# A change to a kernel

A Trainium2 kernel in raw Bass. Each change is traced through the code before it is run; then its result is given, and at the end why.

## The inputs

From the reference program:

~~~python
D_MODEL = 1024
BATCH = 1
SEQ = 256
DEPTH = 2
CONV_DIM = 512
CONV_WIDTH = 3
RET_HEADS = 4
RET_HEAD_DIM = 128
RET_DIM = RET_HEADS * RET_HEAD_DIM
GLA_HEADS = 4
GLA_KEY_HEAD_DIM = 64
GLA_VAL_HEAD_DIM = 128
GLA_KEY_DIM = GLA_HEADS * GLA_KEY_HEAD_DIM
GLA_VAL_DIM = GLA_HEADS * GLA_VAL_HEAD_DIM
GLA_GATE_RANK = 16
GLA_GATE_TAU = 16.0
N_BRANCHES = 3
CHUNK = 64
D_FF = (((8 * D_MODEL + 2) // 3 + 255) // 256) * 256
ROPE_BASE = 10000.0
EPS = 1e-6
IN_COLS = 3 * CONV_DIM + 4 * RET_DIM + 2 * GLA_KEY_DIM + 2 * GLA_VAL_DIM + GLA_GATE_RANK + N_BRANCHES * D_MODEL
GRID_W = 64
CTX_LEN = 256
CONV_K = 31
MLSTM_HEADS = 4
MLSTM_DIM = 1024
MLSTM_HEAD_DIM = MLSTM_DIM // MLSTM_HEADS
MLSTM_CHUNK = 64
M_INIT = -1e30
ATTN_HEADS = 8
ATTN_KV_HEADS = 2
ATTN_GROUP = ATTN_HEADS // ATTN_KV_HEADS
ATTN_HEAD_DIM = 64
ATTN_DIM = ATTN_HEADS * ATTN_HEAD_DIM
KV_DIM = ATTN_KV_HEADS * ATTN_HEAD_DIM
Q_BLOCK = 128
ROPE_THETA = 10000.0
D_FF_2 = 2816
FFN_CONV_K = 3
N_BRANCH = 3
def setup_inputs(seed=0):
    out = dict(first_inputs(seed))
    for name, value in second_inputs(seed + 1).items():
        if name != "x":
            out[name + "_2"] = value
    return out
def setup_inputs(seed=0):
    import zlib
    import numpy as np
    out = dict(_drawn_inputs(seed))
    spreads = {}
    factors = {'ada_b_2': 4.141,
     'norm1_w_2': 8.0,
     'norm2_w_2': 8.0,
     'branch_gate_b_2': 8.0,
     'conv_dw_b_2': 8.0,
     'conv_ln_w_2': 8.0,
     'conv_ln_b_2': 8.0,
     'mlstm_norm_w_2': 8.0,
     'q_norm_w_2': 8.0,
     'k_norm_w_2': 8.0,
     'ffn_conv_b_2': 8.0}
    for name, (base, spread) in spreads.items():
        noise = np.random.default_rng([zlib.crc32(name.encode()), seed]).standard_normal(out[name].shape)
        drawn = base * np.exp(spread * noise) if base else spread * noise
        out[name] = jnp.asarray(drawn.astype(out[name].dtype))
    for name, factor in factors.items():
        out[name] = (out[name] * factor).astype(out[name].dtype)
    return out
~~~

## The kernel

This version passes the check below. Parts that the changes do not touch are left out, as marked.

~~~python
import numpy as np
import concourse.bass as bass
from concourse import mybir
from concourse.alu_op_type import AluOpType as ALU
F32 = mybir.dt.float32
F32R = mybir.dt.float32r
I32 = mybir.dt.int32
ACT = mybir.ActivationFunctionType
AX_X = mybir.AxisListType.X
P = 128
D = 1024
KD = D // P
SEQ = 256
T2 = 2 * SEQ
X_PIECES = 4
CTX, LAT = (0, SEQ), (SEQ, T2)
DEPTH = 2
# ... lines 18 to 20 left out
GH, GK, GV = 4, 64, 128
GTAU = 16.0
RANK = 16
FF = 2816
NFF = FF // P
# ... lines 26 to 36 left out
RAW, SPLIT = 3, 4
MODS = 6
ADA_LAYER = MODS * KD
ADA_UNITS = DEPTH * ADA_LAYER
ADA_SLOTS = 6
ADA_COLS = D // 4
GATES = list(range(3 * KD))
POST1, MID1, PRE1 = 3 * KD, 3 * KD + 1, 3 * KD + 2
FFNS = list(range(3 * KD + 3, 3 * KD + 3 + NFF))
POST2, MID2, PRE2 = FFNS[-1] + 1, FFNS[-1] + 2, FFNS[-1] + 3
N_PLACES = PRE2 + 1
def spread(n, places):
    out = [0] * N_PLACES
    for i in range(n):
        out[places[i * len(places) // n]] += 1
    return out
def ada_places(l):
    counts = spread(14 if l < DEPTH - 1 else 17, GATES[2:])
    for place, n in ((POST1, 3), (MID1, 5), (PRE1, 6)):
        counts[place] += n
    for place, n in enumerate(spread(12 if l < DEPTH - 1 else 17, FFNS[:NFF - 4])):
        counts[place] += n
    if l < DEPTH - 1:
        counts[POST2] += 3
        counts[MID2] += 5
    assert sum(counts) == ADA_LAYER
    at, n = [], l * ADA_LAYER
    for more in counts:
        at.append(list(range(n, n + more)))
        n += more
    return at
ADA_AT = [ada_places(_l) for _l in range(DEPTH)]
ROWS_AT, TURN_AT, MOD_AT = {}, {}, {}
for _l in range(DEPTH):
# ... lines 71 to 79 left out
        self.name, self.array, self.layer, self.rows, self.cols = name, array, layer, rows, cols
# ... lines 81 to 87 left out
    def put(name, array, layer, cols, rows=None):
        out.append(Tile(name, array, layer, full if rows is None else rows, cols))
# ... lines 90 to 230 left out
TILES = stream_tiles()
# ... lines 232 to 238 left out
    def put(block):
        nonlocal n
        blocks[n // UNIT, :, n % UNIT, :block.shape[1]] = block
        n += 1
# ... lines 243 to 260 left out
    at, out = 0, {}
    def put(name, n):
        nonlocal at
        out[name] = (at, n)
        at += n
# ... lines 266 to 295 left out
    for key, (at, n) in VEC.items():
# ... lines 297 to 359 left out
class Expect:
    def __init__(self, engine):
        self.engine, self.seen = engine, {}
    def need(self, sem, more=1):
        self.seen[sem.name] = self.seen.get(sem.name, 0) + more
        self.engine.wait_ge(sem, self.seen[sem.name])
    def later(self, sem, more):
        self.seen[sem.name] = self.seen.get(sem.name, 0) + more
        return self.seen[sem.name]
class Chain:
    def __init__(self, engine, sem):
        self.engine, self.sem, self.n = engine, sem, 0
    def do(self, instruction):
        instruction.then_inc(self.sem, 1)
        self.n += 1
# ... lines 375 to 383 stand in the diff
            self.first_block.append(block)
            n = 1
# ... lines 386 to 391 stand in the diff
        for i, t in enumerate(TILES):
            b0, b1 = self.first_block[i], self.first_block[i] + t.k * t.wide
            for u in range(b0 // UNIT, (b1 - 1) // UNIT + 1):
                last = UNIT * (u + 1) - 1
                if b0 <= last < b1:
                    if t.wide == 2 or last == b1 - 1:
                        self.free[u] = ("tile", self.first_out[i] + self.outs[i])
                    else:
# ... lines 400 to 405 stand in the diff
        if t.array == "w_in" or t.array in ("w_branch_a", "w_branch_b", "w_branch_c", "w_out") or t.name in ("ffu", "ffd"):
            tile_of.setdefault((t.layer, t.name), []).append(i)
    def unit_after(i):
        return (PLACE.first_block[i] + TILES[i].k * TILES[i].wide - 1) // UNIT - 1
    order = [(n - RAW - SPLIT, 0, n) for n in range(N_UNITS)]
    for l in range(DEPTH):
        def at(place):
            if place in GATES:
                return unit_after(tile_of[l, "branch"][place])
            if place < FFNS[0]:
# ... lines 416 to 425 left out
def mixer_stack_kernel(nc, stream, vectors, consts, decay, gla_masks, positions, x_in, ctx_in, out):
    names = set()
    class Region:
        def __init__(self, start, size):
            self.at, self.end = start, start + size
        def put(self, name, shape, dtype=F32):
            size = 4 * int(np.prod(shape[1:]))
            size += -size % 32
            assert self.at + size <= self.end, (name, self.at + size - self.end)
            assert name not in names
            names.add(name)
            t = nc.alloc_sbuf_tensor_at(name, shape, dtype, offset=self.at)
            self.at += size
            return t
        def view(self):
            return Region(self.at, self.end - self.at)
        def part(self, size):
            self.at += size
            assert self.at <= self.end
            return Region(self.at - size, size)
# ... lines 446 to 467 left out
    mix = R1.view().put("mix", [P, KD, T2])
# ... lines 469 to 480 left out
    r = R0.view()
    rq_raw = r.put("rq_raw", [P, RH, 2, SEQ])
# ... lines 483 to 496 stand in the diff
    pos_i = r.put("pos_i", [P, SEQ], I32)
    ang = r.put("ang", [P, SEQ])
# ... lines 499 to 503 left out
    silu_r, silu_g = spare_hi[:, 0:RH, 0:SEQ], spare_hi[:, RH:RH + GH, 0:SEQ]
    conv_in = spare_lo[:, 0:6, 0:SEQ].rearrange("p (b j) n -> p b j n", b=2)
    conv_y = spare_lo[:, 6:8, 0:SEQ]
    ada_raw = [spare_lo[:, 0:4, 0:SEQ], spare_lo[:, 4:8, 0:SEQ], mix[:, 0:4, 0:SEQ], mix[:, 4:8, 0:SEQ],
               spare_hi[:, 0:4, 0:SEQ], spare_hi[:, 4:8, 0:SEQ]]
    ada_rows = zrow[:, 0:ADA_COLS]
    r = RY.view()
    y1_hi = r.put("y1_hi", [P, 12, SEQ], F32R)
    y1_lo = r.put("y1_lo", [P, 12, SEQ], F32R)
# ... lines 513 to 518 left out
    hid_hi = r.put("hid_hi", [P, NFF, SEQ], F32R)
    hid_lo = r.put("hid_lo", [P, NFF, SEQ], F32R)
# ... lines 521 to 567 left out
    hid2_lo = r.put("hid2_lo", [P, FF_HALF, T2], F32R)
    def c_(name):
        return cst[:, CONST[name][0]:CONST[name][0] + CONST[name][1]]
# ... lines 571 to 576 stand in the diff
        return p_sb[:, 0, :] if j % 2 else sd[:, :]
# ... lines 578 to 584 stand in the diff
    ada_loaded = [sem(f"ada_loaded{i}") for i in range(ADA_SLOTS)]
    ada_used = sem("ada_used")
    ada_rows_out = sem("ada_rows_out")
    ada_turned = sem("ada_turned")
    mod_ready = sem("mod_ready")
# ... lines 590 to 592 left out
    tile_done = sem("tile_done")
    tile_out = sem("tile_out")
    x_loaded = [sem(f"x_loaded{i}") for i in range(X_PIECES)]
    ctx_loaded, vec_loaded, ones_loaded, cst_loaded, tables_loaded, stored = [
        sem(n) for n in ("ctx_loaded", "vec_loaded", "ones_loaded", "cst_loaded", "tables_loaded", "stored")]
    trig_args, trig_done = [
        sem(n) for n in ("trig_args", "trig_done")]
    eps_ready, half_ready, silu_c_ready = [
        sem(n) for n in ("eps_ready", "half_ready", "silu_c_ready")]
# ... lines 602 to 604 left out
        sem(n) for n in ("sq_ready", "stat_ready", "std_ready")]
    norm_rows, hi_done, h_ready = [
        sem(n) for n in ("norm_rows", "hi_done", "h_ready")]
    rot_done, qk_ready = [
        sem(n) for n in ("rot_done", "qk_ready")]
    score_done, ret_a_ready, ret_o_done, ret_o_out = [
        sem(n) for n in ("score_done", "ret_a_ready", "ret_o_done", "ret_o_out")]
    logit_done, logit_out, logit_ln = [
        sem(n) for n in ("logit_done", "logit_out", "logit_ln")]
    lev_diff, lev_exp, lev_rows, lev_done, lev_taken = [
        sem(n) for n in ("lev_diff", "lev_exp", "lev_rows", "lev_done", "lev_taken")]
    gla_o_done, gla_o_out = [
        sem(n) for n in ("gla_o_done", "gla_o_out")]
    conv_used = sem("conv_used")
    mean_done, centred = [
# ... lines 620 to 629 stand in the diff
        sem(n) for n in ("aq_scaled", "aq_rot", "aq_ready")]
    av_turned, av_out = [
        sem(n) for n in ("av_turned", "av_out")]
    a_score, a_neg, a_exp, a_prob = [
        sem(n) for n in ("a_score", "a_neg", "a_exp", "a_prob")]
    a_turned, a_pt, a_o_done, a_o_hi, a_o_out = [
        sem(n) for n in ("a_turned", "a_pt", "a_o_done", "a_o_hi", "a_o_out")]
    mg_turned, pre_ready, lsg_ln, lsg_ready = [
        sem(n) for n in ("mg_turned", "pre_ready", "lsg_ln", "lsg_ready")]
    fsum_done, gcol_ready, rows_turned, rows_ready = [
        sem(n) for n in ("fsum_done", "gcol_ready", "rows_turned", "rows_ready")]
    m_score, m_score_out, mx_done = [
        sem(n) for n in ("m_score", "m_score_out", "mx_done")]
    w_arg, w_exp, w_ready, m_acc = [
        sem(n) for n in ("w_arg", "w_exp", "w_ready", "m_acc")]
    em_in, em_out, m_taken, head_done = [
        sem(n) for n in ("em_in", "em_out", "m_taken", "head_done")]
    merge2_used = sem("merge2_used")
    up_zero, fc_rows, fc_gate = [
        sem(n) for n in ("up_zero", "fc_rows", "fc_gate")]
    ff2_rows, ff2_hi, ff2_ready = [
        sem(n) for n in ("ff2_rows", "ff2_hi", "ff2_ready")]
    dve_chain, act_chain = [
        sem(n) for n in ("dve_chain", "act_chain")]
# ... lines 654 to 666 left out
    with nc.Block() as block:
        @block.sync
        def _(sp):
# ... lines 670 to 679 left out
            def load_modulation(unit):
# ... lines 681 to 683 left out
                else:
                    sp.wait_ge(y_rows, 2 * RH * l + (RH if slot < ADA_SLOTS - 1 else 2 * RH))
                    sp.wait_ge(gla_o_out, GH * (l + 1))
# ... lines 687 to 700 left out
            for k in range(KD):
                sp.wait_ge(x_ready, 4 * DEPTH * KD - KD + k + 1)
# ... lines 703 to 717 left out
        def _(pe):
            E = Expect(pe)
            at = {"tile": 0, "unit": -1, "stat": 0, "rows": 0}
            def wait_unit(u):
                if u > at["unit"]:
# ... lines 723 to 732 stand in the diff
                    for k in range(t.k):
                        wait_unit((b + k) // UNIT)
                        slot, i = (b + k) // UNIT % SPLIT, (b + k) % UNIT
                        wh, wl = w_hi[:, slot, i * P:(i + 1) * P], w_lo[:, slot, i * P:(i + 1) * P]
# ... lines 737 to 743 stand in the diff
                        if k == t.k - 1:
                            last.then_inc(tile_done, 1)
                        elif i == UNIT - 1:
                            last.then_inc(unit_used, 1)
                    at["tile"] += 1
            def values(first, count=1):
                for _ in range(count):
                    t, n, b = TILES[at["tile"]], PLACE.first_out[at["tile"]], PLACE.first_block[at["tile"]]
                    for i in range(PLACE.outs[at["tile"]]):
                        acc = bank_of(n + i)[:, 0:2 * P]
# ... lines 754 to 761 left out
                        last.then_inc(tile_done, 1)
                    at["tile"] += 1
            def row_sum(i, n, row, c0, c1, weights=ones):
# ... lines 765 to 769 left out
                last = nc.tensor.matmul(STAT[:, c0:c1], weights, row, start=i == 0, stop=i == n - 1)
# ... lines 771 to 777 left out
            def projected(x_hi, x_lo, c0, c1, cols, fresh):
                product(x_hi, x_lo, c0, c1, KD, fresh=fresh)
# ... lines 780 to 802 stand in the diff
                    modulation_unit(unit)
                if (l, place) in TURN_AT:
                    turn_modulation(TURN_AT[l, place])
            pe.wait_ge(ones_loaded, 16)
            c0, c1 = LAT
            for l in range(DEPTH):
                norm_sums(c0, c1)
                if l:
                    modulation_at(l - 1, PRE2)
                pe.wait_ge(cst_loaded, 16)
                outs = {}
                for step, i in MIX1:
# ... lines 815 to 819 left out
                    elif step == "diag" or step == "take":
# ... lines 821 to 823 left out
                        else:
                            pe.wait_ge(tile_out, outs["g"])
                            if l:
                                turn_modulation(MODS * l - 1)
                        for h in range(GH):
# ... lines 829 to 831 left out
                            bank = X[1 + h % 2]
# ... lines 833 to 847 left out
                    elif step == "rot":
                        pe.wait_ge(tile_out, outs["r", i])
# ... lines 850 to 864 left out
                    elif step == "mix":
                        pe.wait_ge(tile_out, outs["rv"])
# ... lines 867 to 878 left out
                    elif step == "gout":
                        E.need(lev_taken)
                        pe.wait_ge(tile_out, outs["gv"])
                        for h in range(GH):
                            if h:
                                pe.wait_ge(gla_o_out, GH * l + h)
# ... lines 885 to 887 left out
                            nc.tensor.matmul(o[:, P:SEQ], gv[:, 1, h * P:(h + 1) * P], g_acc[:, h, 2, :],
                                             start=False, stop=True).then_inc(gla_o_done, 1)
# ... lines 890 to 895 stand in the diff
                        product(h_hi, h_lo, c0, c1)
                        product(y1_hi[:, 4 * b:4 * b + 4, :], y1_lo[:, 4 * b:4 * b + 4, :], 0, SEQ)
# ... lines 898 to 904 stand in the diff
                norm_sums(c0, c1)
                modulation_at(l, PRE1)
# ... lines 907 to 913 stand in the diff
            for l in range(DEPTH):
                c0 = 0 if l < DEPTH - 1 else SEQ
# ... lines 916 to 918 left out
                steps, before = att_steps(l), att_before(l)
                outs = {}
                for step, i in mixer2(l):
                    if step in ("c", "mq", "mo"):
                        product(h_hi, h_lo, c0, T2, 2, fresh=h_ready if (step, i) == ("c", 0) else None)
                    elif step in ("q", "gate"):
# ... lines 925 to 931 left out
                    elif step == "branch":
# ... lines 933 to 935 left out
                        late = (y_ready, (0, 0, KD - 2)[b]) if f == 0 and b != 1 else None
# ... lines 937 to 947 left out
                    elif step == "vturn":
                        pe.wait_ge(tile_out, outs["v", 0])
# ... lines 950 to 952 left out
                    elif step == "gturn":
                        pe.wait_ge(tile_out, outs["mg", 0])
# ... lines 955 to 973 left out
                    elif step == "att":
# ... lines 975 to 978 left out
                        if i < len(steps):
                            q, j, g, keys = steps[i]
                            rows = slice(AD * g, AD * g + AD)
                            if i >= 2:
                                pe.wait_ge(a_exp, before + i - 1)
# ... lines 984 to 992 left out
                        if i >= 2:
                            q, j, g, keys = steps[i - 2]
                            E.need(a_pt)
                            if g == 0 and i > 2:
                                pe.wait_ge(a_o_out, (before + i - 2) // 2)
# ... lines 998 to 1020 left out
                    elif step == "mscore":
# ... lines 1022 to 1026 left out
                        pe.wait_ge(tile_out, outs["mk", i])
# ... lines 1028 to 1046 left out
                    elif step == "acc":
                        h, d, n = i
                        n_head = l * MH + h
                        if n == 0 and d == 0:
                            pe.wait_ge(tile_out, outs["mv", h])
# ... lines 1052 to 1056 left out
                        for j in range(3):
                            acc = X[3] if j == 0 else X[j - 1]
# ... lines 1059 to 1076 left out
        def _(act):
# ... lines 1078 to 1080 left out
            def split_through(u):
                while at["unit"] <= min(u, N_UNITS - 1):
                    n = at["unit"]
                    act.wait_ge(raw_loaded[n % RAW], 16 * (n // RAW + 1))
                    if n >= SPLIT:
                        kind, count = PLACE.free[n - SPLIT]
                        act.wait_ge(tile_done if kind == "tile" else unit_used, count)
                    nc.scalar.activation(w_hi[:, n % SPLIT, :], raw[:, n % RAW, :], ACT.Copy).then_inc(hi_ready, 1)
                    at["unit"] += 1
            def next_tile():
                i = at["tile"]
                first, t = PLACE.first_block[i], TILES[i]
                last = (first + t.k * t.wide - 1) // UNIT
                split_through(first // UNIT + SPLIT - 1 if t.wide == 2 else last + SPLIT - 1)
                at["tile"] += 1
                return PLACE.first_out[i]
# ... lines 1097 to 1103 stand in the diff
            def take_values(dst, v):
# ... lines 1105 to 1111 stand in the diff
            def squares_of_x(c0, c1, updated=True):
                for k in range(KD):
# ... lines 1114 to 1118 left out
            def root(c0, c1, n, dst=sd):
                nc.scalar.preload_act_table(ACT.Sqrt)
                E.need(stat_ready)
                nc.scalar.activation(dst[:, c0:c1], STAT[:, c0:c1], ACT.Sqrt, bias=eps[:, 0:1], scale=1.0 / n)\
                    .then_inc(std_ready, 1)
            def split_norm(c0, c1):
                for k in range(KD):
                    E.need(norm_rows)
                    nc.scalar.activation(h_hi[:, k, c0:c1], work[:, k, c0:c1], ACT.Copy).then_inc(hi_done, 1)
            def split_shifted(n, l, c0):
                for k in range(KD):
                    E.need(norm_rows)
                    for i in range(c0 // SEQ, 2):
                        part = slice(i * SEQ, (i + 1) * SEQ)
# ... lines 1133 to 1135 left out
            def take_rows(x0, x1):
                c0, c1 = LAT
                for f in range(KD + 1):
                    if f < KD:
                        take(mix[:, f, c0:c1], x0, x1)
                    if f:
                        act.wait_ge(tile_out, E.seen[tile_done.name] - (f < KD))
# ... lines 1143 to 1152 left out
            for l in range(DEPTH):
# ... lines 1154 to 1157 left out
                def split_y(b, rows):
                    E.need(y_rows)
                    nc.scalar.activation(y1_hi[:, b, :], rows, ACT.Copy).then_inc(y_hi_done, 1)
                def square_heads(o, i):
                    nc.scalar.activation(o_sq[:, i, :], o[:, 2 * i:2 * i + 2, :], ACT.Square).then_inc(sq_ready, 1)
                for step, i in MIX1:
# ... lines 1164 to 1212 left out
                    elif step == "mix":
                        E.need(ret_o_done)
                        nc.scalar.activation(o_ret[:, i, :], X[4][:, 0:SEQ], ACT.Copy).then_inc(ret_o_out, 1)
                    elif step == "gout":
                        for h in range(GH):
                            E.need(gla_o_done)
                            nc.scalar.activation(o_gla[:, h, :], X[4][:, 0:SEQ], ACT.Copy).then_inc(gla_o_out, 1)
                    elif step == "norm":
                        E.need(centred)
                        square_heads(o_ret, i)
                        root(0, T2, RD)
                    elif step == "split":
                        for j in range(2):
# ... lines 1226 to 1238 stand in the diff
                            for j in range(2, RH):
                                split_y(4 + j, o_ret[:, j, :])
# ... lines 1241 to 1249 left out
                take_rows(0, SEQ)
                root(c0, c1, D)
# ... lines 1252 to 1265 stand in the diff
            act.wait_ge(ctx_loaded, 16)
            act.wait_ge(half_ready, 1)
            for l in range(DEPTH):
                c0 = 0 if l < DEPTH - 1 else SEQ
# ... lines 1270 to 1274 left out
                steps, before = att_steps(l), att_before(l)
                outs = {}
                for step, i in mixer2(l):
# ... lines 1278 to 1314 left out
                    elif step == "qsq":
                        a = c0 if i < AG else 0
                        act.wait_ge(tile_out, outs["q", i] if i < AG else outs["k", 0])
# ... lines 1318 to 1333 left out
                    elif step == "att":
# ... lines 1335 to 1340 left out
                        if 1 <= i <= len(steps):
                            keys, b = steps[i - 1][3], (i - 1) % 2
                            E.need(a_turned)
                            if i > 2:
                                act.wait_ge(a_o_done, before + i - 2)
                            nc.scalar.activation(pt_sb[:, b, 0:keys], X[2 + b][:, 0:keys], ACT.Copy).then_inc(a_pt, 1)
                        if i >= 2 and steps[i - 2][2] == 1:
                            q, j, _, _ = steps[i - 2]
                            act.wait_ge(a_o_done, before + i - 1)
# ... lines 1350 to 1364 left out
                    elif (step, i) == ("ln", 3):
                        C.settle()
                        for t in range(4):
                            nc.scalar.activation(y2_hi[:, t, cols], cy[:, t, cols], ACT.Copy).then_inc(y_hi_done, 1)
                    elif step == "mscore":
                        for t in range(4):
                            E.need(m_score)
                            nc.scalar.activation(s_sb[:, t, cols], X[t % 2][:, cols], ACT.Copy).then_inc(m_score_out, 1)
                    elif step == "em":
# ... lines 1374 to 1377 left out
                        nc.scalar.activation(em[:, cols], X[4][:, cols], ACT.Exp, scale=-1.0).then_inc(em_out, 1)
                    elif step == "warg":
# ... lines 1380 to 1383 left out
                        nc.scalar.activation(w, w, ACT.Exp, scale=-1.0).then_inc(w_exp, 1)
# ... lines 1385 to 1395 left out
                act.wait_ge(tile_done, outs["gate", (2, KD - 1)])
                for f in range(KD):
                    E.need(merged_rows)
                    nc.scalar.activation(h_hi[:, f, cols], mix[:, f, cols], ACT.Copy).then_inc(merged_hi, 1)
# ... lines 1400 to 1404 left out
                for half in range(2):
                    n0 = NFF * l + FF_HALF * half
                    for t in range(FF_HALF + 2):
# ... lines 1408 to 1412 left out
                        if 1 <= t <= FF_HALF:
                            E.need(fc_rows)
                            g = fc[:, (t - 1) % 2, 1, cols]
                            nc.scalar.activation(g, g, ACT.Silu).then_inc(fc_gate, 1)
                        if t >= 2:
                            E.need(ff2_rows)
                            nc.scalar.activation(hid2_hi[:, t - 2, cols], fh[:, t % 2, cols], ACT.Copy).then_inc(ff2_hi, 1)
                    take_update(c0, T2, half == 1 and l < DEPTH - 1)
        @block.vector
        def _(dve):
# ... lines 1423 to 1425 left out
            MUL, ADD, SUB = ALU.mult, ALU.add, ALU.subtract
# ... lines 1427 to 1452 left out
            def add_normed(name, l):
# ... lines 1454 to 1458 left out
                written = []
# ... lines 1460 to 1468 left out
            def rotation_angles():
# ... lines 1470 to 1476 left out
                for dst, quarter in ((ang2, 0.25), (ang, 0.0)):
# ... lines 1478 to 1481 left out
                    src = ang
                    for part in TURN:
                        C.do(V.scalar_tensor_tensor(dst[:, :], turns[:, :], -float(part), src[:, :], MUL, ADD))
                        C.settle()
                        src = dst
                    if quarter:
                        C.do(V.tensor_scalar(dst[:, :], dst[:, :], float(np.pi / 2), None, ADD))
                        C.settle()
                    last = V.tensor_scalar(dst[:, :], dst[:, :], 3.1415925, -3.1415925, ALU.min, ALU.max)
                    if quarter:
                        C.do(last)
# ... lines 1493 to 1503 stand in the diff
            def modulation_at(l, place):
                if (l, place) in MOD_AT:
                    add_modulation(MOD_AT[l, place])
                if (l, place) in ROWS_AT:
                    take_modulation(ROWS_AT[l, place])
# ... lines 1509 to 1512 left out
            for l in range(DEPTH):
# ... lines 1514 to 1522 left out
                def head_norm(o, i, name):
# ... lines 1524 to 1528 left out
                    for h in (2 * i, 2 * i + 1):
                        gate = (silu_r if o is o_ret else silu_g)[:, h, :]
                        V.tensor_tensor(o[:, h, :], o[:, h, :], gate, MUL).then_inc(y_rows, 1)
# ... lines 1532 to 1537 left out
                for step, i in MIX1:
# ... lines 1539 to 1557 left out
                    elif step == "rot":
                        dve.wait_ge(tile_out, outs["r", i])
# ... lines 1560 to 1568 left out
                        V.tensor_tensor(rqk[:, i, :, :], rqk[:, i, :, :], rq_raw[:, i, :, :], ADD).then_inc(qk_ready, 1)
# ... lines 1570 to 1607 left out
                    elif step == "conv":
                        if i == 0:
                            C.do(V.memset(zrow[:, 0:2], 0.0))
                        dve.wait_ge(tile_out, outs["c", i])
# ... lines 1612 to 1622 left out
                        V.tensor_copy(y1_hi[:, i, :], y).then_inc(conv_used, 1)
# ... lines 1624 to 1629 left out
                    elif step == "mean":
                        for j in range(2):
                            E.need(mean_done)
                            two = o_ret[:, 2 * j:2 * j + 2, :]
                            V.scalar_tensor_tensor(two, X[3 * j][:, :].rearrange("p (a n) -> p a n", a=2), -1.0 / RD, two,
                                                   MUL, ADD).then_inc(centred, 1)
                        due = E.seen[mean_done.name]
                        dve.wait_ge(centred, due)
                    elif step == "norm":
                        dve.wait_ge(tile_out, outs["rg"])
                        head_norm(o_ret, i, "ret_gn_w")
                    elif step == "split":
# ... lines 1642 to 1654 stand in the diff
                                head_norm(o_gla, f // 2, "gla_gn_w")
# ... lines 1656 to 1690 stand in the diff
                inverse_root(c0, T2)
                streams = [(i, slice(i * SEQ, (i + 1) * SEQ)) for i in range(c0 // SEQ, 2)]
                for k in range(KD + 2):
                    if k < KD:
                        for i, part in streams:
                            last = V.scalar_tensor_tensor(work[:, k, part], xs[:, k, part], gain[:, n, k, i:i + 1],
                                                          sd[:, part], MUL, MUL)
# ... lines 1698 to 1705 left out
            def add_gated(part_of_mod, l, c0, signal, next_norm):
                for f in range(KD):
                    E.need(tile_out)
                    for i in range(c0 // SEQ, 2):
                        part = slice(i * SEQ, (i + 1) * SEQ)
# ... lines 1711 to 1737 left out
            for l in range(DEPTH):
# ... lines 1739 to 1752 left out
                steps, before = att_steps(l), att_before(l)
                outs = {}
                COUNT = {"c": 2, "q": 1, "k": 1, "v": 1, "mg": 1, "mq": 2, "mk": 2, "mv": 4, "mo": 2, "gate": 1, "branch": 1}
                for step, i in mixer2(l):
                    if step in COUNT:
                        outs[step, i] = E.later(tile_out, COUNT[step])
                    elif step == "glu":
                        for j in range(2):
                            dve.wait_ge(tile_out, outs["c", i + j])
                            V.scalar_tensor_tensor(z2[:, j, first:2, PAD:PAD + SEQ], by_stream(cin[:, j, 1, cols]), 1.0,
                                                   by_stream(cin[:, j, 0, cols]), ADD, MUL).then_inc(cin_used, 1)
# ... lines 1764 to 1787 left out
                    elif step == "qrot":
# ... lines 1789 to 1794 left out
                        V.tensor_tensor(x, x, a_rot[:, :], ADD).then_inc(aq_ready, 1)
# ... lines 1796 to 1834 left out
                    elif step == "att":
# ... lines 1836 to 1848 left out
                        if i >= 2 and steps[i - 2][2] == 1:
                            q, j, _, _ = steps[i - 2]
                            E.need(a_o_hi)
                            V.tensor_tensor(y2_lo[:, 4 + j, q * P:(q + 1) * P], X[4][:, 0:P],
                                            y2_hi[:, 4 + j, q * P:(q + 1) * P], SUB).then_inc(a_o_out, 1)
                    elif (step, i) == ("ln", 0):
# ... lines 1855 to 1858 left out
                        last.then_inc(centred, 1)
                        dve.wait_ge(centred, 2 * DEPTH + l + 1)
# ... lines 1861 to 1869 left out
                    elif step == "merge":
                        b, f = i
                        dve.wait_ge(tile_out, outs["branch", i])
                        g, y = gate_rows(b, f)[:, cols], branch_sb[:, f % 2, cols]
                        if b == 0:
                            V.scalar_tensor_tensor(mix[:, f, cols], g, 1.0, y, ADD, MUL).then_inc(merge2_used, 1)
# ... lines 1876 to 1879 left out
                        V.tensor_tensor(mix[:, f, cols], mix[:, f, cols], y, ADD).then_inc(merge2_used, 1)
                        if b == 2:
                            dve.wait_ge(merge2_used, KD * (3 * l + b) + f + 1)
                            dve.sem_inc(merged_rows, 1)
# ... lines 1884 to 1932 left out
                    elif step == "hout":
                        dve.wait_ge(tile_out, outs["mo", i])
# ... lines 1935 to 1950 left out
                for f in range(KD):
                    E.need(merged_hi)
                    V.tensor_tensor(h_lo[:, f, cols], mix[:, f, cols], h_hi[:, f, cols], SUB).then_inc(merged_ready, 1)
                add_gated(2, l, c0, True, True)
                norm2(1, l, c0)
                dve.wait_ge(h_ready, KD * (DEPTH * 2 + 2 * l + 2))
# ... lines 1957 to 2016 left out
~~~

## The check

Each version is built for the chip and then run in the instruction-level simulator with its race detector on. The run must end, and the outputs must be finite and agree with the reference within bounds. A version can fail by a data race, a semaphore race, a deadlock, NaN or inf, wrong values, a read of memory that it has not written, or a refusal by the build. The simulator fills memory that was never written with NaN and refuses most reads of bytes that still belong to an earlier tile.

## Change 1, to the kernel above

~~~diff
--- before.py
+++ after.py
@@ -375,9 +375,15 @@
         return self.n
     def settle(self, n=None):
         self.engine.wait_ge(self.sem, self.n if n is None else n)
+MIXER_BANKS, OPEN_BANKS = [0, 1], [0, 1, 3, 6, 7]
+def banks_for(t):
+    if t.array in ("w_branch_a", "w_branch_b", "w_branch_c", "w_out", "w_ffn_gate", "w_ffn_up", "w_ffn_down"):
+        return OPEN_BANKS
+    return OPEN_BANKS if (t.array, t.name) == ("w_in", "gate") else MIXER_BANKS
 class Place:
     def __init__(self):
         self.first_out, self.first_block, self.outs = [], [], []
+        self.bank, self.before, last_out = [], [], {}
         out = block = 0
         for t in TILES:
             self.first_out.append(out)
@@ -386,6 +392,12 @@
             if t.wide == 2:
                 n = 2 if t.array == "w_in" else T2 // P
             self.outs.append(n)
+            pool = banks_for(t)
+            for i in range(out, out + n):
+                at = pool[(pool.index(self.bank[-1]) + 1) % len(pool)] if i and self.bank[-1] in pool else pool[0]
+                self.bank.append(at)
+                self.before.append(last_out.get(at, 0))
+                last_out[at] = i + 1
             out += n
             block += t.k * t.wide
         self.free, ends = [None] * N_UNITS, 0
@@ -400,6 +412,8 @@
                         ends += 1
                         self.free[u] = ("unit", ends)
 PLACE = Place()
+GATES_AT = [next(i for i, t in enumerate(TILES) if (t.array, t.name, t.layer) == ("w_in", "gate", l)) for l in range(DEPTH)]
+FFN_AT = [next(i for i, t in enumerate(TILES) if (t.name, t.layer) == ("ffg", l)) for l in range(DEPTH)]
 def load_order():
     tile_of = {}
     for i, t in enumerate(TILES):
@@ -483,14 +497,10 @@
     rqk = r.put("rqk", [P, RH, 2, SEQ])
     r = R0.view()
     gate1 = r.put("gate1", [P, 2, SEQ])
-    branch1 = r.put("branch1", [P, 2, SEQ])
-    prod1 = r.put("prod1", [P, 2, SEQ])
-    r.part(2 * 1024)
+    r.part(2 * 4 * 2 * SEQ + 2 * 1024)
     o_sq = r.put("o_sq", [P, 2, 2 * SEQ])
     r = R0.view()
     ff_g = r.put("ff_g", [P, 2, SEQ])
-    ff_u = r.put("ff_u", [P, 2, SEQ])
-    ff_p = r.put("ff_p", [P, 2, SEQ])
     r = R1.view()
     g_acc = r.put("g_acc", [P, GH, 3, P])
     g_cum = r.put("g_cum", [P, 2, SEQ])
@@ -571,6 +581,8 @@
     def v_(name, l, i=0, n=1):
         return vec[:, VEC[name, l][0] + i:VEC[name, l][0] + i + n]
     ident, ones = c_("ident"), c_("ones")
+    def turned_at(part):
+        return X[4][:, 0:2 * P] if part == MODS - 1 else X[1 + part % 2][:, 2 * P:4 * P]
     def query_squares(j):
         return pt_sb[:, 0, :] if j % 2 else a_sq[:, :]
     def query_roots(j):
@@ -578,7 +590,7 @@
     def gate_rows(b, f):
         return wgt[:, f, :] if b == 0 and f < EARLY else gate_sb[:, f % 2, :]
     banks = [nc.alloc_psum_tensor(f"bank{i}", [P, T2], F32) for i in range(8)]
-    LIN, STAT, X = banks[0:2], banks[2], banks[3:8]
+    STAT, X = banks[2], banks[3:8]
     def sem(name):
         return nc.alloc_semaphore(name)
     raw_loaded = [sem(f"raw_loaded{i}") for i in range(RAW)]
@@ -620,10 +632,10 @@
         sem(n) for n in ("mean_done", "centred")]
     y_rows, y_hi_done, y_ready = [
         sem(n) for n in ("y_rows", "y_hi_done", "y_ready")]
-    merge_used, merged_rows, merged_hi, merged_ready = [
-        sem(n) for n in ("merge_used", "merged_rows", "merged_hi", "merged_ready")]
-    ff_rows, ff_hi, ff_ready = [
-        sem(n) for n in ("ff_rows", "ff_hi", "ff_ready")]
+    gate_out, merged_rows, merged_hi, merged_ready = [
+        sem(n) for n in ("gate_out", "merged_rows", "merged_hi", "merged_ready")]
+    ff_gate, ff_rows, ff_hi = [
+        sem(n) for n in ("ff_gate", "ff_rows", "ff_hi")]
     cin_used, cy_ready, ln_rows = [
         sem(n) for n in ("cin_used", "cy_ready", "ln_rows")]
     aq_scaled, aq_rot, aq_ready = [
@@ -723,10 +735,10 @@
                     pe.wait_ge(lo_ready, u + 1)
                     at["unit"] = u
             def bank_of(n):
-                if n >= len(LIN):
-                    pe.wait_ge(tile_out, n - len(LIN) + 1)
-                return LIN[n % len(LIN)]
-            def product(x_hi, x_lo, c0, c1, count=1, fresh=None, late=None):
+                if PLACE.before[n]:
+                    pe.wait_ge(tile_out, PLACE.before[n])
+                return banks[PLACE.bank[n]]
+            def product(x_hi, x_lo, c0, c1, count=1, fresh=None, late=None, more=1):
                 for i_tile in range(count):
                     t, n, b = TILES[at["tile"]], PLACE.first_out[at["tile"]], PLACE.first_block[at["tile"]]
                     acc = bank_of(n)[:, c0:c1]
@@ -737,7 +749,7 @@
                         if late and late[1] == k:
                             E.need(late[0])
                         if fresh and i_tile == 0:
-                            E.need(fresh)
+                            E.need(fresh, more)
                         nc.tensor.matmul(acc, wh, x_hi[:, k, c0:c1], start=k == 0, stop=False)
                         nc.tensor.matmul(acc, wh, x_lo[:, k, c0:c1], start=False, stop=False)
                         last = nc.tensor.matmul(acc, wl, x_hi[:, k, c0:c1], start=False, stop=k == t.k - 1)
@@ -780,23 +792,20 @@
                 row_sum(0, 1, work[:, 0, cols[0]:cols[1]], *cols)
             def modulation_unit(unit):
                 part, k, slot = unit // KD, unit % KD, unit % ADA_SLOTS
-                acc = X[1 + part % 3]
+                acc = X[1 + part % 2]
                 pe.wait_ge(ada_loaded[slot], 16 * (unit // ADA_SLOTS + 1))
                 if unit == 0:
                     pe.wait_ge(silu_c_ready, 1)
-                if k == 0 and part >= 3:
-                    pe.wait_ge(ada_rows_out, part - 2)
+                if k == 0 and part >= 2:
+                    pe.wait_ge(mod_ready, part - 1)
                 for j in range(4):
                     last = nc.tensor.matmul(acc[32 * j:32 * j + 2, 0:ADA_COLS], silu_c[:, k, :], ada_raw[slot][:, j, :],
                                             start=k == 0, stop=k == KD - 1)
                 last.then_inc(ada_used, 1)
             def turn_modulation(part):
                 pe.wait_ge(ada_rows_out, part + 1)
-                pe.wait_ge(gla_o_out, GH * (part // MODS + 1))
-                if part:
-                    pe.wait_ge(mod_ready, part)
                 for j in range(2):
-                    last = nc.tensor.transpose(X[4][:, j * P:(j + 1) * P], ada_rows[:, j * P:(j + 1) * P], ident)
+                    last = nc.tensor.transpose(turned_at(part)[:, j * P:(j + 1) * P], ada_rows[:, j * P:(j + 1) * P], ident)
                 last.then_inc(ada_turned, 1)
             def modulation_at(l, place):
                 for unit in ADA_AT[l][place]:
@@ -890,6 +899,8 @@
                     elif step == "norm":
                         row_sum(0, 1, o_sq[:, i, :], 0, T2)
                     outs[step] = outs[step, i] = PLACE.first_out[at["tile"]]
+                pe.wait_ge(centred, 2 * (l + 1))
+                pe.wait_ge(gla_o_out, GH * (l + 1))
                 for b in range(3):
                     E.need(y_ready)
                     for f in range(KD):
@@ -898,7 +909,8 @@
                         if b == 0 and f in (1, 3):
                             row_sum(0, 1, o_sq[:, f // 2, :], 0, T2)
                         modulation_at(l, KD * b + f)
-                product(y1_hi, y1_lo, 0, SEQ, KD, fresh=merged_ready)
+                E.seen[tile_out.name] = PLACE.first_out[GATES_AT[l] + 4 * KD]
+                product(y1_hi, y1_lo, 0, SEQ, KD, fresh=tile_out, more=2)
                 modulation_at(l, POST1)
                 row_sum(0, 1, work[:, 0, c0:c1], c0, c1)
                 modulation_at(l, MID1)
@@ -907,7 +919,8 @@
                 for t in range(NFF):
                     product(h_hi, h_lo, c0, c1, 2, fresh=None if t else h_ready)
                     modulation_at(l, FFNS[t])
-                product(hid_hi, hid_lo, 0, SEQ, KD, fresh=ff_ready)
+                E.seen[tile_out.name] = PLACE.first_out[FFN_AT[l]]
+                product(hid_hi, hid_lo, 0, SEQ, KD, fresh=tile_out, more=2)
                 modulation_at(l, POST2)
                 row_sum(0, 1, work[:, 0, c0:c1], c0, c1)
                 modulation_at(l, MID2)
@@ -1097,7 +1110,7 @@
             def take(dst, c0, c1, func=ACT.Copy, scale=1.0, bias=0.0):
                 n = next_tile()
                 E.need(tile_done)
-                src = LIN[n % len(LIN)][:dst.shape[0], c0:c1]
+                src = banks[PLACE.bank[n]][:dst.shape[0], c0:c1]
                 if len(dst.shape) == 3:
                     src = src.rearrange("p (s n) -> p s n", n=SEQ)
                 nc.scalar.activation(dst, src, func, bias=bias, scale=scale).then_inc(tile_out, 1)
@@ -1105,7 +1118,7 @@
                 n = next_tile()
                 for i in range(PLACE.outs[at["tile"] - 1]):
                     E.need(tile_done)
-                    nc.scalar.activation(dst[:, i, v * 2 * P:(v + 1) * 2 * P], LIN[(n + i) % len(LIN)][:, 0:2 * P],
+                    nc.scalar.activation(dst[:, i, v * 2 * P:(v + 1) * 2 * P], banks[PLACE.bank[n + i]][:, 0:2 * P],
                                          ACT.Copy).then_inc(tile_out, 1)
             def square(k, src, c0, c1, done):
                 nc.scalar.activation(work[:, k, c0:c1], src[:, k, c0:c1], ACT.Square).then_inc(done, 1)
@@ -1226,13 +1239,18 @@
                             split_y(4 + 2 * i + j, o_ret[:, 2 * i + j, :])
                 def merged(f):
                     E.need(merged_rows)
-                    nc.scalar.activation(y1_hi[:, f, :], mix[:, f, c0:c1], ACT.Copy).then_inc(merged_hi, 1)
+                    src = banks[PLACE.bank[PLACE.first_out[GATES_AT[l] + 2 * (2 * KD + f) + 1]]]
+                    nc.scalar.activation(y1_hi[:, f, :], src[:, 0:SEQ], ACT.Copy, scale=0.5).then_inc(merged_hi, 1)
                 for b in range(3):
                     for f in range(KD):
+                        n = next_tile()
                         if b or f >= 2:
-                            act.wait_ge(merge_used, 3 * KD * l + KD * b + f - 1)
-                        take(gate1[:, f % 2, :], c0, c1, ACT.Tanh, scale=0.5)
-                        take(branch1[:, f % 2, :], 0, SEQ, scale=0.5)
+                            act.wait_ge(tile_out, n - 2)
+                        E.need(tile_done)
+                        nc.scalar.activation(gate1[:, f % 2, :], banks[PLACE.bank[n]][:, c0:c1], ACT.Tanh, scale=0.5)\
+                            .then_inc(gate_out, 1)
+                        next_tile()
+                        E.later(tile_done, 1)
                         if b == 2 and f:
                             merged(f - 1)
                         if b == 0 and f == 0:
@@ -1252,14 +1270,19 @@
                 squares_of_x(c0, c1)
                 root(c0, c1, D)
                 split_norm(c0, c1)
-                for t in range(NFF):
-                    take(ff_g[:, t % 2, :], c0, c1, ACT.Silu)
-                    take(ff_u[:, t % 2, :], c0, c1)
-                    if t >= 1:
+                for t in range(NFF + 1):
+                    if t < NFF:
+                        n = next_tile()
+                        if t >= 2:
+                            act.wait_ge(ff_rows, NFF * l + t - 1)
+                        E.need(tile_done)
+                        nc.scalar.activation(ff_g[:, t % 2, :], banks[PLACE.bank[n]][:, c0:c1], ACT.Silu).then_inc(ff_gate, 1)
+                        next_tile()
+                        E.later(tile_done, 1)
+                    if t:
                         E.need(ff_rows)
-                        nc.scalar.activation(hid_hi[:, t - 1, :], ff_p[:, (t - 1) % 2, :], ACT.Copy).then_inc(ff_hi, 1)
-                E.need(ff_rows)
-                nc.scalar.activation(hid_hi[:, NFF - 1, :], ff_p[:, (NFF - 1) % 2, :], ACT.Copy).then_inc(ff_hi, 1)
+                        src = banks[PLACE.bank[PLACE.first_out[FFN_AT[l] + 2 * (t - 1) + 1]]]
+                        nc.scalar.activation(hid_hi[:, t - 1, :], src[:, c0:c1], ACT.Copy).then_inc(ff_hi, 1)
                 take_rows(0, SEQ)
                 root(c0, c1, D)
             act.wait_ge(mod_ready, MODS * DEPTH)
@@ -1493,11 +1516,11 @@
                 last.then_inc(trig_args, 1)
             def take_modulation(part):
                 dve.wait_ge(ada_used, KD * (part + 1))
-                V.tensor_copy(ada_rows, X[1 + part % 3][:, 0:ADA_COLS]).then_inc(ada_rows_out, 1)
+                V.tensor_copy(ada_rows, X[1 + part % 2][:, 0:ADA_COLS]).then_inc(ada_rows_out, 1)
             def add_modulation(part):
                 l, i = part // MODS, part % MODS * KD
                 dve.wait_ge(ada_turned, part + 1)
-                turned = X[4][:, 0:2 * P].rearrange("p (c j r) -> p j c r", c=2, j=4)[:, :, :, 0:2]
+                turned = turned_at(part).rearrange("p (c j r) -> p j c r", c=2, j=4)[:, :, :, 0:2]
                 bias = v_("ada_b_2", l, i, KD).rearrange("p (j c) -> p j c", c=2).unsqueeze(3).to_broadcast([P, 4, 2, 2])
                 V.tensor_tensor(mod[:, l, i:i + KD, :].rearrange("p (j c) s -> p j c s", c=2), turned, bias, ADD)\
                     .then_inc(mod_ready, 1)
@@ -1642,13 +1665,17 @@
                         head_low(o_ret, i, 4)
                 def merged_low(f):
                     E.need(merged_hi)
-                    V.tensor_tensor(y1_lo[:, f, :], mix[:, f, SEQ:T2], y1_hi[:, f, :], SUB).then_inc(merged_ready, 1)
+                    src = banks[PLACE.bank[PLACE.first_out[GATES_AT[l] + 2 * (2 * KD + f) + 1]]]
+                    V.scalar_tensor_tensor(y1_lo[:, f, :], src[:, 0:SEQ], 0.5, y1_hi[:, f, :], MUL, SUB).then_inc(tile_out, 2)
                 for b in range(3):
                     for f in range(KD):
-                        E.need(tile_out, 2)
-                        g, y, p = gate1[:, f % 2, :], branch1[:, f % 2, :], prod1[:, f % 2, :]
+                        n = PLACE.first_out[GATES_AT[l] + 2 * (KD * b + f) + 1]
+                        g, y = gate1[:, f % 2, :], banks[PLACE.bank[n]][:, 0:SEQ]
+                        E.later(tile_out, 2)
+                        E.need(gate_out)
+                        dve.wait_ge(tile_done, n + 1)
                         if b == 0:
-                            V.scalar_tensor_tensor(mix[:, f, SEQ:T2], g, 1.0, y, ADD, MUL).then_inc(merge_used, 1)
+                            V.scalar_tensor_tensor(mix[:, f, SEQ:T2], g, 1.0, y, ADD, MUL).then_inc(tile_out, 2)
                             if f == 0:
                                 head_low(o_ret, 1, 4)
                             if f in (1, 3):
@@ -1656,35 +1683,34 @@
                             elif f in (2, 4):
                                 head_low(o_gla, f // 2 - 1, 8)
                         else:
-                            V.scalar_tensor_tensor(p, g, 1.0, y, ADD, MUL).then_inc(merge_used, 1)
-                            dve.wait_ge(merge_used, 3 * KD * l + KD * b + f + 1)
-                            last = V.tensor_tensor(mix[:, f, SEQ:T2], mix[:, f, SEQ:T2], p, ADD)
-                            if b == 2:
-                                last.then_inc(merged_rows, 1)
+                            C.do(V.scalar_tensor_tensor(y, g, 1.0, y, ADD, MUL))
+                            C.settle()
+                            dve.wait_ge(tile_out, n + 1 - 2 * KD)
+                            if b == 1:
+                                V.tensor_tensor(mix[:, f, SEQ:T2], mix[:, f, SEQ:T2], y, ADD).then_inc(tile_out, 2)
+                            else:
+                                V.tensor_tensor(y, mix[:, f, SEQ:T2], y, ADD).then_inc(merged_rows, 1)
                                 if f:
                                     merged_low(f - 1)
-                            else:
-                                written = C.do(last)
                         modulation_at(l, KD * b + f)
-                        if b == 1:
-                            C.settle(written)
                 merged_low(KD - 1)
                 add_normed("norm_mix_post", l)
                 dve.wait_ge(x_ready, KD * (2 * l + 1))
                 norm1("norm_ffn_pre", l)
-                for t in range(NFF):
-                    E.need(tile_out, 2)
-                    if t >= 2:
-                        dve.wait_ge(ff_ready, NFF * l + t - 1)
-                    V.tensor_tensor(ff_p[:, t % 2, :], ff_g[:, t % 2, :], ff_u[:, t % 2, :], MUL).then_inc(ff_rows, 1)
+                for t in range(NFF + 1):
+                    if t < NFF:
+                        n = PLACE.first_out[FFN_AT[l] + 2 * t + 1]
+                        u = banks[PLACE.bank[n]][:, c0:c1]
+                        E.later(tile_out, 2)
+                        E.need(ff_gate)
+                        dve.wait_ge(tile_done, n + 1)
+                        V.tensor_tensor(u, ff_g[:, t % 2, :], u, MUL).then_inc(ff_rows, 1)
                     if t:
-                        dve.wait_ge(ff_hi, NFF * l + t)
-                        V.tensor_tensor(hid_lo[:, t - 1, :], ff_p[:, (t - 1) % 2, :], hid_hi[:, t - 1, :], SUB)\
-                            .then_inc(ff_ready, 1)
-                    modulation_at(l, FFNS[t])
-                dve.wait_ge(ff_hi, NFF * (l + 1))
-                V.tensor_tensor(hid_lo[:, NFF - 1, :], ff_p[:, (NFF - 1) % 2, :], hid_hi[:, NFF - 1, :], SUB)\
-                    .then_inc(ff_ready, 1)
+                        E.need(ff_hi)
+                        src = banks[PLACE.bank[PLACE.first_out[FFN_AT[l] + 2 * (t - 1) + 1]]]
+                        V.tensor_tensor(hid_lo[:, t - 1, :], src[:, c0:c1], hid_hi[:, t - 1, :], SUB).then_inc(tile_out, 2)
+                    if t < NFF:
+                        modulation_at(l, FFNS[t])
                 add_normed("norm_ffn_post", l)
             dve.wait_ge(mod_ready, MODS * DEPTH)
             def norm2(n, l, c0):
~~~

### Trace

1. Hunks, in diff order.
- `banks_for`, `PLACE.bank`, `PLACE.before`: outputs go to banks 0,1 or 0,1,3,6,7.
- `GATES_AT`, `FFN_AT`: tile indices.
- R0: `branch1`, `prod1`, `ff_u`, `ff_p` removed; padding added.
- `turned_at`: bank 7 for part 5, else columns 256:512 of bank 4 or 5. `LIN` goes.
- Semaphores: `gate_out`, `ff_gate` arrive; `merge_used`, `ff_ready` go.
- `bank_of`, `product(more=)`.
- Modulation: two accumulator banks, new `mod_ready` wait, two waits dropped from the turn.
- PE: waits on `centred` and `gla_o_out`; `E.seen[tile_out.name]` set twice.
- ACT: `take`, `take_values`, branch loop, `merged`, FFN loop.
- DVE: modulation reads, branch loop, `merged_low`, FFN loop. All but the modulation reads now work in PSUM and add 2 to `tile_out`.

2. R0 layout. The two removed tensors are 2·256·4 = 2048 bytes each, 4096 together. `2 * 4 * 2 * SEQ` = 4096, so `o_sq` keeps its offset. Nothing grows.

3. Bank rotation. With n the gate output of pair f, the branch is n+1. Five banks give gate n a previous holder n-5 (`before` = n-4), and branch n+1 holder n-4 (`before` = n-3). Releases come in twos, so n-3 is met at n-2, when pair f-2 is released. On leaving the open pool from bank 3, 6 or 7, the next output takes bank 0 with its own `last_out`. The count is cumulative, so no holder is lost.

4. Do banks 3, 6, 7 still hold mixer data at the first gate? The means are in `X[3 * j]`, banks 3 and 6; DVE reads them and increments `centred` twice a layer. PE waits for 2, then 4. Bank 7 is read by ACT into `o_ret` and `o_gla`; `gla_o_out` reaches 4 and 8, and the means consume all of `o_ret` first. Both waits precede the first product.

5. Can two engines race on `tile_out`? ACT's earlier takes precede its `gate_out` increment in ACT's strict FIFO, and DVE adds 2 only after `E.need(gate_out)`. During the branches only DVE increments. At the end `E.seen[tile_out.name] = PLACE.first_out[GATES_AT[l] + 4 * KD]` is the value before pair 16; w_out's k=0 needs +2, k=7 needs +16, which is pair 23. ACT's first w_out take needs that product's `tile_done`. FFN is the same: base `first_out[FFN_AT[l]]`, k=0 needs +2, k=21 needs +44. The handoffs are ordered both ways.

6. Branch loop, b=0. f=0: ACT reads the gate bank and increments `gate_out`; DVE waits `tile_done` at n+1, reads the other bank, writes `mix`, adds 2. f=2: ACT waits `tile_out` at n-2, exactly pair 0 released, so `gate1` slot 0 is free. The gate bank is released only after DVE has seen `gate_out`, hence after ACT's read.

7. b=1, f=0. DVE writes y in place, settles the chain, then waits `n+1-2*KD` = n-15, the value after pair (0,0). Both RAWs (y and `mix`) are covered. Each instruction has one PSUM input, `g` and `mix` being SBUF; the Trainium skill's PSUM page makes a second PSUM tensor input invalid, which is not met. Output is fp32.

8. b=2, is there a cycle? DVE f=1 writes its sum, then `merged_low(0)` needs `merged_hi`; ACT iteration 1 runs `merged(0)` after gate 1. PE pair 2's branch waits for pair 0's release, just produced. ACT iteration 2 waits n-2, the same release. ACT's `next_tile` for branch f waits at most for a unit of that tile or earlier, and PE can run that tile once pair f-2 is released, which does not need `merged(f-1)`. Iteration 7 then leaves `merged_low(7)` after the loop. ACT's closing `merged` lies in an unchanged or omitted line.

9. Values: the 0.5 moved from each branch to the end. `merged` uses `scale=0.5` and the low part is src·0.5 - hi, so the sum agrees. `y1_hi[:, 0]` is overwritten only after gate (2,1) is done, past all reads of blocks 0 to 7 by b=0 and b=1.

10. FFN. t=0: DVE waits `ff_gate` and `tile_done` n+1, multiplies in place. t=1: ACT takes gate 1, then `ff_rows` 1, writes `hid_hi[0]`; DVE multiplies pair 1, waits `ff_hi` 1, writes the low part, adds 2. t=2: ACT waits `ff_rows` at 1, freeing slot 0. t=22 handles only pair 21. PE's pair t branch waits for pair t-2, released in DVE iteration t-1. Gate and up both lie in columns c0:c1. DVE's binding of `c0, c1` is in omitted lines.

11. Modulation. Part p+2 uses part p's bank and waits `mod_ready` p+1, so DVE's read of the turned half has ended before `start=True` clears that bank's bits, which the Trainium skill's PSUM page says cover the whole bank. Part p+1 is in the other bank. Turn p follows the row read, after part p's accumulation closed.

12. Does the stricter wait deadlock? Layer 0 cumulative units: gates 14, POST1 17, MID1 22, PRE1 28. Unit 24 (part 3) in PRE1 needs part 1 added; part 1 ended at unit 15 in POST1. A turn by MID1 suffices; the table building `TURN_AT` and `MOD_AT` is omitted. In layer 1 unit 72 sits in MID1 and needs part 7, ended in the gates; unit 80 in FFNS[1] needs part 8, ended in MID1. Each has a place or more between. The printed lines show no cycle.

13. Dropped waits in the turn. `gla_o_out` guarded bank 7, now used only by part 5, whose turn in layer 1 follows `tile_out` for "g", past all FFN-down reads. The dropped `mod_ready` protected the old shared turned bank; parts p and p+1 now alternate. Part 5 after 4 goes to bank 7. Row reuse of `ada_rows` follows `ada_turned` through DVE's add-before-take order.

14. Weighing: no fault follows from printed lines. The riskiest access is the in-place PSUM product held across engines, closed by `gate_out`/`tile_done` before it and the +2 on `tile_out` after its last reader. Residual risk lies in the omitted modulation places and early uses of banks 4 and 5 in layer 1. The forecast is a pass.

Verdict before the run: it passes the check (chance of passing: 77 in 100).

### Result

The version deadlocked.

~~~text
DeadlockException: Deadlock detected!
simulate(): machine quiescent with 42 timeline(s) still parked — deadlock:
  core 0 I-1645: parked on SemWait { wait: SyncWait { sync_type: semaphore, id: 113, ant_name: Some("hi_ready"), wait_mode: sem_ge_reg, wait_value: None, wait_reg: Some("Pool_tmp_1642") }, receive_overhead_ns: 35 }
  core 0 I-21288: parked on SemWait { wait: SyncWait { sync_type: semaphore, id: 116, ant_name: Some("tile_done"), wait_mode: sem_ge_imm, wait_value: Some(98), wait_reg: None }, receive_overhead_ns: 8 }
  core 0 I-25974: parked on SemWait { wait: SyncWait { sync_type: semaphore, id: 167, ant_name: Some("ff_gate"), wait_mode: sem_ge_imm, wait_value: Some(1), wait_reg: None }, receive_overhead_ns: 11 }
  core 0 I-393: parked on SemWait { wait: SyncWait { sync_type: semaphore, id: 109, ant_name: Some("ada_used"), wait_mode: sem_ge_imm, wait_value: Some(25), wait_reg: None }, receive_overhead_ns: 0 }
  core 0 I-4235: parked on SemWait { wait: SyncWait { sync_type: semaphore, id: 112, ant_name: Some("mod_ready"), wait_mode: sem_ge_imm, wait_value: Some(2), wait_reg: None }, receive_overhead_ns: 29 }
[cut]
~~~

## Trying a fix

PE holds mod_ready at 2: unit 24 opens part 3, and the new `if k == 0 and part >= 2` asks for part 1 added. Units 0 to 23 are done, so ada_used cannot reach 25. DVE is already at ff_gate 1, which needs PE's first FFN product, behind PRE1; part 1 is added after that, likely at an FFNS place. tile_done 98 and Pool's hi_ready likely only follow; the message is cut. Step 12 assumed a turn by MID1 would do. Waiting only for part 1's rows could close the same loop, since those are likely taken late too, and it would leave the turned half unguarded. A repair must give part 3 a bank that part 1 does not hold: `part % 3` again, with bank 6 left out of OPEN_BANKS, and the wait moved to part-3's addition, mod_ready part-2. Layer 1's unit 72 in MID1 had the same exposure and is mended too.

~~~diff
--- before.py
+++ after.py
@@ -376,5 +376,5 @@
     def settle(self, n=None):
         self.engine.wait_ge(self.sem, self.n if n is None else n)
-MIXER_BANKS, OPEN_BANKS = [0, 1], [0, 1, 3, 6, 7]
+MIXER_BANKS, OPEN_BANKS = [0, 1], [0, 1, 3, 7]
 def banks_for(t):
     if t.array in ("w_branch_a", "w_branch_b", "w_branch_c", "w_out", "w_ffn_gate", "w_ffn_up", "w_ffn_down"):
@@ -583,5 +583,5 @@
     ident, ones = c_("ident"), c_("ones")
     def turned_at(part):
-        return X[4][:, 0:2 * P] if part == MODS - 1 else X[1 + part % 2][:, 2 * P:4 * P]
+        return X[4][:, 0:2 * P] if part == MODS - 1 else X[1 + part % 3][:, 2 * P:4 * P]
     def query_squares(j):
         return pt_sb[:, 0, :] if j % 2 else a_sq[:, :]
@@ -793,10 +793,10 @@
             def modulation_unit(unit):
                 part, k, slot = unit // KD, unit % KD, unit % ADA_SLOTS
-                acc = X[1 + part % 2]
+                acc = X[1 + part % 3]
                 pe.wait_ge(ada_loaded[slot], 16 * (unit // ADA_SLOTS + 1))
                 if unit == 0:
                     pe.wait_ge(silu_c_ready, 1)
-                if k == 0 and part >= 2:
-                    pe.wait_ge(mod_ready, part - 1)
+                if k == 0 and part >= 3:
+                    pe.wait_ge(mod_ready, part - 2)
                 for j in range(4):
                     last = nc.tensor.matmul(acc[32 * j:32 * j + 2, 0:ADA_COLS], silu_c[:, k, :], ada_raw[slot][:, j, :],
@@ -1517,5 +1517,5 @@
             def take_modulation(part):
                 dve.wait_ge(ada_used, KD * (part + 1))
-                V.tensor_copy(ada_rows, X[1 + part % 2][:, 0:ADA_COLS]).then_inc(ada_rows_out, 1)
+                V.tensor_copy(ada_rows, X[1 + part % 3][:, 0:ADA_COLS]).then_inc(ada_rows_out, 1)
             def add_modulation(part):
                 l, i = part // MODS, part % MODS * KD
~~~

Part 3 now waits for part 0, whose last unit is in the gates, so PRE1 no longer depends on the FFN loop. With four open banks both outputs of a pair reuse those of pair f-2, a release the branch already needed. Unit 80 in FFNS[1] needs part 7, which ends in GATES[21]. The omitted place tables and FFN or layer 1 faults hidden by the early stop keep the risk real, but a pass is likelier. Chance of passing: 73 in 100.

The patched version passed the check.

The pass bears out that unit 24's wait closed the loop. The patch cures it and gives up bank 6 in the open rotation: in the steady rotation a gate now waits for pair f-2's release, not pair f-3's. That part 1's addition comes late follows from the message: `mod_ready` is short of 2 while DVE, whose `add_modulation` raises it, is parked at `ff_gate` 1. The place of that addition, and that part 1's rows are taken late, were guessed from left-out lines, and no run tested layer 1's unit 72 alone. The try's "must" is too strong: turning and adding part 1 before the FFN loop could also break the loop, but that was not run. The patched version was not run on a chip.

## Why change 1 failed

A wait must not stand in front of work that its own signal depends on. Here the signal is DVE's `add_modulation`, and DVE reaches its FFN calls of `modulation_at` only behind `E.need(ff_gate)`. The rule comes from the code and the message.

Before the change, the wait was on `ada_rows_out` at `part - 2`, from part 3 on. Part 3 thus needed only part 0's rows, from a part that ends in the gates.

A chip would hang too: the Trainium skill's page on debugging hangs lists unsatisfiable semaphore waits as a cause.

The trace in hindsight. Step 12 went wrong. It found the right unit and the right wait, then closed with "A turn by MID1 suffices". `mod_ready` is incremented by DVE's `add_modulation`, not by PE's turn, and the step never asked where DVE runs it.

The printed DVE sequence is `merged_low(KD - 1)`, `add_normed`, the `x_ready` wait, `norm1`, then the FFN loop. PE calls `modulation_at(l, PRE1)` before any FFN product. Laying the two side by side makes the cycle the natural reading, though the bodies of the norm helpers were not all visible.

"Each has a place or more between" is also unsound for layer 1. Unit 72 in MID1 needed part 7 added, and its last unit 63 falls at `GATES[21]`, leaving few DVE places before the FFN. In the patched version unit 72 needs only part 6, whose last unit 55 falls at `GATES[11]`. Whether the old wait would hang there was not run.

To carry over. When a wait on one queue is added or made to ask for a later event, here part 1's addition in place of part 0's rows, find the call on the other queue that signals it, and check that nothing before that call depends on work issued after the wait. Distance in numbered places is not enough where one engine may not visit every place.
